# A change to a kernel

A Trainium2 kernel in raw Bass. Each change is traced through the code before it is run; then its result is given, and at the end why.

## The inputs

From the reference program:

~~~python
D_MODEL = 1024
BATCH = 1
SEQ = 512
DEPTH = 2
GRID_W = 64
CTX_LEN = 256
N_MIXERS = 4
Q_BLOCK = 128
ROPE_BASE = 10000.0
EPS = 1e-6
F32 = jnp.float32
MLA_HEADS = 16
MLA_Q_RANK = 384
MLA_KV_RANK = 256
MLA_NOPE = 64
MLA_ROPE = 32
MLA_V = 64
MLA_WIDTH = MLA_HEADS * MLA_V
GLA_HEADS = 4
GLA_DK = D_MODEL // 2
GLA_DV = D_MODEL
GLA_GATE_RANK = 16
GLA_GATE_NORM = 16.0
GLA_CHUNK = 64
GQA_HEADS = 16
GQA_KV_HEADS = 4
GQA_HEAD_DIM = 64
GQA_WIDTH = GQA_HEADS * GQA_HEAD_DIM
SSD_INNER = 2 * D_MODEL
SSD_HEAD_DIM = 64
SSD_HEADS = SSD_INNER // SSD_HEAD_DIM
SSD_GROUPS = 4
SSD_STATE = 128
SSD_CONV = 5
SSD_CHUNK = 64
SSD_XBC = SSD_INNER + 2 * SSD_GROUPS * SSD_STATE
N_EVEN = (DEPTH + 1) // 2
N_ODD = DEPTH // 2
SSM_WIDTH = D_MODEL // 4
SSM_GROUP = 16
SSM_GROUPS = SSM_WIDTH // SSM_GROUP
SSM_STATE = 64
GMLP_WIDTH = D_MODEL - SSM_WIDTH
GMLP_HEAD = 128
GMLP_HEADS = GMLP_WIDTH // GMLP_HEAD
CHUNK = 128
EVEN_IN = SSM_WIDTH + 2 * GMLP_WIDTH
CONV_WIDTH = 3
D_FF = 2816
def setup_inputs(seed=0):
    out = dict(first_inputs(seed))
    for name, value in second_inputs(seed + 1).items():
        if name != "x":
            out[name + "_2"] = value
    return out
def setup_inputs(seed=0):
    import zlib
    import numpy as np
    out = dict(_drawn_inputs(seed))
    spreads = {}
    factors = {'mla_q_norm': 8.0,
     'mla_kv_norm': 8.0,
     'gla_b_gf': 4.978,
     'gla_b_gb': 5.019,
     'gla_o_norm': 3.257,
     's5_b_glu_2': 31.568}
    for name, (base, spread) in spreads.items():
        noise = np.random.default_rng([zlib.crc32(name.encode()), seed]).standard_normal(out[name].shape)
        drawn = base * np.exp(spread * noise) if base else spread * noise
        out[name] = __import__('jax').numpy.asarray(drawn.astype(out[name].dtype))
    for name, factor in factors.items():
        out[name] = (out[name] * factor).astype(out[name].dtype)
    return out
~~~

## The kernel

This version passes the check below. Parts that the changes do not touch are left out, as marked.

~~~python
from contextlib import ExitStack
import numpy as np
import concourse.bass as bass
from concourse import mybir
D, T, TC = 1024, 512, 256
N = T + TC
P = 128
KD = D // P
TX, TCX, TN = T // P, TC // P, N // P
H, NOPE, ROPE, HV = 16, 64, 32, 64
QR, KVR = 384, 256
GH, GK, GV = 4, 128, 256
# ... lines 13 to 22 left out
AHEAD = 7
# ... lines 24 to 47 left out
SAT, _at = {}, 0
for _n, _w in SPLITS:
    SAT[_n] = _at
# ... lines 51 to 53 left out
PAIRS = H // 2
UNITS = [(2 * p + i, q) for p in range(PAIRS) for q in range(TN) for i in range(2)]
NU = len(UNITS)
# ... lines 57 to 65 left out
class Plan:
    def __init__(self):
        self.index, self.free, self.first, self.count = {}, [], [], []
        self.split, self.units, self.ada = [], [], 0
        self.last = {}
        self.slot, self.before, self.in_slot, self.turn = [], [], {}, 0
        def tile(key, free, weights=(), again=None, slots=None):
            self.index[key] = n = len(self.free)
            self.free.append(free)
            slot = (slots or range(BANKS2))[self.turn % len(slots or range(BANKS2))]
            self.turn += 1
            self.slot.append(slot)
            self.before.append(self.in_slot.get(slot))
            self.in_slot[slot] = n
            start = len(self.split)
            if again is not None:
                start, weights_n = self.first[self.index[again]], self.count[self.index[again]]
            else:
                weights_n = len(weights)
                for w in weights:
                    if len(self.split) % UT == 0:
                        self.units.append(("split", len(self.split) // UT))
                    self.split.append(w)
            self.first.append(start)
            self.count.append(weights_n)
            for i in range(start, start + weights_n):
                self.last[("split", i // UT)] = len(self.free) - 1
        def ada(layer, j, slots=None):
            for half in range(2):
                self.units.append(("raw", self.ada))
                self.last[("raw", self.ada)] = len(self.free)
                self.ada += 1
            tile(("ada", layer, j), [("arow", 12 * layer + j + 1)], slots=slots)
        def ada_t(layer, j, slots=None):
            tile(("adaT", layer, j), [("mod", 12 * layer + j + 1)], slots=slots)
        def ktiles(name, m, k=KD):
            return [(name, i, m) for i in range(k)]
        def norm(name):
            tile(("ss", name), [("n_rs", 2 * NI[name] + 1)])
        for j in range(8):
            ada(0, j)
            if j:
                ada_t(0, j - 1)
        ada_t(0, 7)
        norm("n0")
        for m in range(5):
            tile(("c", m), [("craw", m + 1)], ktiles("win0", m))
        for m in range(8):
            tile(("gate0", m), [("gate0", m + 1)], ktiles("win0", 6 + m))
            if m == 1:
# ... lines 116 to 126 stand in the diff
        vt = [("uv", k, m) for k in range(2) for m in range(8)]
        for t in range(TN):
            tile(("v", t), [("v", t + 1)], vt, None if t == 0 else ("v", 0))
# ... lines 130 to 136 stand in the diff
        for u in range(NU):
            p, q, i = u // (2 * TN), u // 2 % TN, u % 2
            if u + 2 < NU:
                score(u + 2)
            if i == 0 and u:
# ... lines 142 to 155 stand in the diff
        norm("n1")
        tile("r", [("gr", 1)], ktiles("gr", 0))
        def decay(h, d):
            tile((("gf", "gb")[d], h), [("g_min", 2 * h + d + 1), ("g_log", 6 * h + 3 * d + 1)])
        tile(("gq", 0), [("gq", 1)], ktiles("gin", 0))
        decay(0, 0)
        decay(0, 1)
        for h in range(GH):
            tile(("gk", h), [("gk", h + 1)], ktiles("gin", 4 + h))
            w = [("gin", k, 8 + 2 * h + m) for k in range(KD) for m in range(2)]
            for l in range(8):
                for t in here(GV_AT, l):
                    tile(("gv", h, t), [("gv", 3 * h + t + 1)], w, None if t == 0 else ("gv", h, 0))
                for m in here(GG_AT, l):
                    tile(("gg", h, m), [("gg", 2 * h + m + 1)], ktiles("gin", 16 + 2 * h + m))
                tile(("lev", h, l), [("lev", 8 * h + l + 1)])
            if h + 1 < GH:
                tile(("gq", h + 1), [("gq", h + 2)], ktiles("gin", h + 1))
# ... lines 174 to 231 left out
        self.first_use = {}
# ... lines 233 to 235 left out
PLAN = Plan()
class Serial:
    def __init__(self, engine, sem, own):
        self.engine, self.sem, self.own, self.counts = engine, sem, own, {}
    def __call__(self, instruction, name=None):
# ... lines 241 to 244 left out
def hf_of(j):
    return SAT[f"act{j // (2 * FH)}{j // FH % 2}"] + j % FH + 1
def build(nc, a):
    fp32, fp22 = mybir.dt.float32, mybir.dt.float32r
    ALU, ACT, AX = mybir.AluOpType, mybir.ActivationFunctionType, mybir.AxisListType
    plan = PLAN
    ctx = ExitStack()
    sems = {}
    def sem(name):
        if name not in sems:
            sems[name] = ctx.enter_context(nc.semaphore("s_" + name))
        return sems[name]
    def sb(name, shape, dt=fp32):
        return ctx.enter_context(nc.sbuf_tensor(name, [P] + shape, dt))
    def place(at, name, shape, dt=fp32):
        scope = ExitStack()
        if at:
            scope.enter_context(nc.sbuf_tensor(f"before_{name}", [P, at], fp32))
        t = scope.enter_context(nc.sbuf_tensor(name, [P] + shape, dt))
        scope.close()
# ... lines 265 to 270 stand in the diff
        vec = sb("vec", [NV])
        ident, ones = sb("ident", [P]), sb("ones", [2 * P])
        hf = sb("hf", [2, N])
        sq = sb("sq", [3, N])
        acc, rstd = sb("acc", [N]), sb("rstd", [N])
        small2 = sb("small2", [2])
        eps1 = sb("eps1", [2])
        mod = sb("mod", [2, 48])
# ... lines 279 to 285 stand in the diff
        Olo = place(2560, "Olo", [KD, N], fp22)
        Chi, Clo = place(20992, "Chi", [5, N], fp22), place(24832, "Clo", [5, N], fp22)
        craw = place(28672, "craw", [5, N])
        cnd = place(34848, "cnd", [KD, 32])
        Q, K = (place(28672 + 3072 * i, n, [2, 2, N]) for i, n in enumerate(["Q", "K"]))
        Pr, PT, arow = sq, hf, rstd
        small = place(34816, "small", [3, 8])
        Ahi, Alo = place(20992, "Ahi", [KD, N], fp22), place(27136, "Alo", [KD, N], fp22)
        gR, masks = place(33280, "gR", [N]), place(34048, "masks", [8, P])
        ghi, glo = place(2048, "ghi", [KD, T], fp22), place(6144, "glo", [KD, T], fp22)
        wg = place(10240, "wg", [2, 512])
        gv, S = place(11264, "gv", [TN, GV]), place(12800, "S", [2, 4, GV])
        ex = place(14848, "ex", [2, 2, T])
        gk, bF, nB = (place(16896 + N * i, n, [N]) for i, n in enumerate(["gk", "bF", "nB"]))
        kT = place(19200, "kT", [N])
        gG = place(19968, "gG", [2, T])
        gq, At, Am = (place(T * i, n, [T]) for i, n in enumerate(["gq", "At", "Am"]))
        edge = place(3 * T, "edge", [20])
        Fhi, Flo = place(0, "Fhi", [FH, T], fp22), place(5632, "Flo", [FH, T], fp22)
        cv = place(11264, "cv", [3, 2, T])
        tmp = place(33280, "tmp", [2, 2 * T])
# ... lines 307 to 326 left out
        def _(sy):
            ns = {}
            for c, (kind, i) in enumerate(plan.units):
                if c >= RAW:
# ... lines 331 to 333 left out
                    else:
                        sy.wait_ge(sem("psum"), plan.last[(was, j)] + 1)
# ... lines 336 to 341 left out
        def _(pe):
            at = [0]
            def tile(key):
                n = plan.index[key]
                assert n == at[0], (key, n, at[0])
                at[0] += 1
                if plan.before[n] is not None:
                    for name, value in plan.free[plan.before[n]]:
                        pe.wait_ge(sem(name), value)
                return PS[plan.slot[n]]
            def done(last):
                last.then_inc(sem("psum"), 1)
# ... lines 354 to 366 left out
            def linear(key, hi, lo, k_at, ready, cols, offset=0, ks=None, col0=0):
                ps = PS[plan.slot[plan.index[key]]]
                ks = ks or list(range(plan.count[plan.index[key]]))
                for i, k in enumerate(ks):
                    if ready is not None:
                        pe.wait_ge(sem("lo"), ready + i)
# ... lines 373 to 385 left out
            def ada(layer, j):
                ps = tile(("ada", layer, j))
                for m in range(2):
                    n = 24 * layer + 2 * j + m
                    c = plan.unit_at[("raw", n)]
                    pe.wait_ge(sem(f"ld{c % RAW}"), 16 * (c // RAW + 1))
                    for k in range(KD):
                        g = 32 * (k % 4)
                        last = nc.tensor.matmul(ps[g:g + 32, m * P:(m + 1) * P], cnd[:, k, :],
                                                raw[:, c % RAW, k * P:(k + 1) * P], start=k < 4, stop=k >= 4)
                done(last)
            def ada_t(layer, j):
                ps = tile(("adaT", layer, j))
                pe.wait_ge(sem("arow"), 12 * layer + j + 1)
                for m in range(2):
                    last = nc.tensor.matmul(ps[:, 2 * m:2 * m + 2], arow[:, (2 * (j % 2) + m) * P:(2 * (j % 2) + m + 1) * P], sel[:, :],
                                            start=True, stop=True)
                done(last)
            BOTH, XO = [(0, T), (T, N)], [(0, T)]
            pe.wait_ge(sem("cnd"), 1)
# ... lines 406 to 412 stand in the diff
            pe.wait_ge(sem("ones"), 2)
            norm("n0")
            for m in range(5):
                tile(("c", m))
                done(linear(("c", m), Hhi, Hlo, 0, SAT["n0"] + 1, BOTH))
            for m in range(8):
# ... lines 419 to 422 left out
                if m == 3:
                    norm("ckv")
            tile("kr")
            done(linear("kr", Hhi, Hlo, 0, None, BOTH))
            def queries0(h):
                tile(("Q", h))
                done(linear(("Q", h), Chi, Clo, 0, None, BOTH))
            def keys0(p):
                tile(("K", p))
                done(linear(("K", p), Chi, Clo, 3, None, BOTH))
            pe.wait_ge(sem("lo"), SAT["ckv"] + 2)
            queries0(0)
            queries0(1)
            keys0(0)
            for t in range(TN):
# ... lines 438 to 443 left out
                done(last)
            def score(u):
                h, q = UNITS[u]
# ... lines 447 to 461 stand in the diff
                pe.wait_ge(sem("pta"), TN * p + q + 1)
                pe.wait_ge(sem("ptb"), TN * p + q + 1)
                keys = unit_keys(q)
                for n, t in enumerate(keys):
                    for i in range(2):
                        h = 2 * p + i
                        last = nc.tensor.matmul(ps[64 * i:64 * i + 64, 0:P], V[:, t, h * HV:(h + 1) * HV],
                                                PT[:, i, n * P:(n + 1) * P], start=n == 0, stop=n == len(keys) - 1)
                done(last)
            pe.wait_ge(sem("v"), TN)
            more = [(0, j) for j in range(8, 12)] + [(1, j) for j in range(12)]
            score(0)
            score(1)
            for u in range(NU):
                p, q, i = u // (2 * TN), u // 2 % TN, u % 2
                if u + 2 < NU:
                    score(u + 2)
                if i == 0 and u:
                    out(*divmod(u // 2 - 1, TN))
                ps = tile(("PT", u))
                pe.wait_ge(sem("pn"), u + 1)
                for n in range(len(unit_keys(q))):
# ... lines 484 to 497 stand in the diff
                for k in range(KD):
                    pe.wait_ge(sem("ol"), k + 1)
                    w = tuple(weights(("l0", m), k))
                    for c0, c1 in BOTH:
                        last = product(ps[:, c0:c1], w, (Ohi[:, k, c0:c1], Olo[:, k, c0:c1]), k == 0, k == KD - 1)
# ... lines 503 to 505 left out
            done(linear("r", Ahi, Alo, 0, SAT["n1"] + 1, BOTH))
# ... lines 507 to 509 left out
            def decay(h, d):
# ... lines 511 to 513 left out
                for c0, c1 in BOTH:
                    last = nc.tensor.matmul(ps[:, c0:c1], wg[0:32, d, h * P:(h + 1) * P], gR[0:32, c0:c1],
# ... lines 516 to 638 left out
            def ffn(l):
                norm(f"ffn{l}")
                for f in range(2):
# ... lines 642 to 647 left out
                    for m in range(8):
                        tile(("dn", l, f, m))
                        done(linear(("dn", l, f, m), Fhi, Flo, 0, SAT[f"act{l}{f}"] + 1, XO))
            ffn(0)
            norm("mix1")
            for m in range(8):
                tile(("ch", m))
                for part in range(2):
                    last = linear(("ch", m), Ahi, Alo, 0, SAT["mix1"] + 1, XO, offset=KD * part,
# ... lines 657 to 660 left out
            for m in range(8):
                tile(("od", m))
                done(linear(("od", m), Fhi, Flo, 0, SAT["od"] + 1, XO))
            ffn(1)
            norm("f2")
            assert at[0] == len(plan.free)
        @block.scalar
        def _(ac):
# ... lines 669 to 675 stand in the diff
            ac.dma_start(CX[:, :, :], a["ctxT"]).then_inc(sem("cl"), 16)
            nc.scalar.preload_act_table_set(LOG_EXP)
            do = Serial(ac, sem, "act")
            converted = [0]
            def convert(n):
                while converted[0] < plan.nsplit:
                    s = converted[0]
                    if s >= CONV and plan.last[("split", s - CONV)] > n:
                        break
# ... lines 685 to 691 stand in the diff
                        ac.wait_ge(sem("psum"), plan.last[("split", s - CONV)] + 1)
                    nc.scalar.activation(whi[:, s % CONV, :], raw[:, c % RAW, :], ACT.Copy).then_inc(sem("whi"), 1)
                    converted[0] += 1
                    split_at.append(n)
            def psum(key):
                n = plan.index[key]
                convert(n - 1)
                ac.wait_ge(sem("psum"), n + 1)
                if key[0] in EAGER:
                    convert(n)
                return PS[plan.slot[n]]
            def act(out, in_, f, bias=None, scale=1.0, sem_name=None, accum=None):
                kw = {} if accum is None else {"accum_out": accum}
                if bias is not None:
                    kw["bias"] = bias
                do(nc.scalar.activation(out, in_, f, scale=scale, **kw), sem_name)
            def squares(name, tiles, waits):
                i = NI[name]
                for k in range(NORMS[i][1]):
                    g = NK[i] + k
                    if g >= 3:
                        g3 = g - 3
                        j = max(x for x in range(len(NORMS)) if NK[x] <= g3)
                        ac.wait_ge(sem("n_acc"), NA[j] + max(1, g3 - NK[j]))
                    for name_, value in waits(k):
                        ac.wait_ge(sem(name_), value)
                    for src, c0, c1 in tiles(k):
                        act(sq[:, g % 3, c0:c1], src, ACT.Square, sem_name="n_sq")
            def root(name):
# ... lines 721 to 724 left out
                if i:
                    ac.wait_ge(sem("n_use"), i)
                act(rstd[:, 0:n], ps[:, 0:n], ACT.Ln, eps1[:, 0:1], 1.0 / width, "n_rs")
                act(rstd[:, 0:n], rstd[:, 0:n], ACT.Exp, None, -0.5, "n_rs")
            split = [0]
            def high(dst):
# ... lines 731 to 737 stand in the diff
            ac.wait_ge(sem("xl"), 16)
            ac.wait_ge(sem("cl"), 16)
            both = lambda k: [(X[:, k, :], 0, T), (CX[:, k, :], T, N)]
            only = lambda k: [(X[:, k, :], 0, T)]
# ... lines 742 to 745 left out
            for m in range(5):
                ps = psum(("c", m))
                act(craw[:, m, :], ps[:, 0:N], ACT.Copy, sem_name="craw")
            squares("cq", lambda k: [(craw[:, k, :], 0, N)], lambda k: [])
            squares("ckv", lambda k: [(craw[:, 3 + k, :], 0, N)], lambda k: [])
            for m in range(8):
                ps = psum(("gate0", m))
                act(gate0[:, m, :], ps[:, 0:N], ACT.Silu, sem_name="gate0")
# ... lines 754 to 756 left out
                    root("cq")
                    for k in range(3):
                        high(Chi[:, k, :])
                if m == 3:
# ... lines 761 to 775 stand in the diff
            for t in range(TN):
                ps = psum(("v", t))
                act(V[:, t, :], ps[:, :], ACT.Copy, sem_name="v")
            nc.scalar.preload_act_table_set(LOG_EXP)
            def softmax(u):
                n = P * len(unit_keys(UNITS[u][1]))
                ps = psum(("S", u))
                if u >= 3:
                    ac.wait_ge(sem("psum"), plan.index[("PT", u - 3)] + 1)
                ac.wait_ge(sem("mx"), u + 1)
                act(Pr[:, u % 3, 0:n], ps[:, 0:n], ACT.Exp, small[:, 0, u % 8:u % 8 + 1], 1.0, "p",
                    small[:, 1, u % 8:u % 8 + 1])
            def normalise(u):
                ac.wait_ge(sem("rc"), u + 1)
                n = P * len(unit_keys(UNITS[u][1]))
                act(Pr[:, u % 3, 0:n], Pr[:, u % 3, 0:n], ACT.Copy, None, small[:, 2, u % 8:u % 8 + 1], "pn")
            def pair_high(p):
                ac.wait_ge(sem("og"), TN * p + TN)
                act(Ohi[:, p, :], gate0[:, p, :], ACT.Copy, sem_name="oh")
            softmax(0)
            softmax(1)
# ... lines 797 to 809 stand in the diff
                        pair_high(p - 1)
            pair_high(PAIRS - 1)
            for m in range(8):
                psum(("l0", m))
            squares("n1", both, lambda k: [("resid", k + 1), ("residc", k + 1)])
            ac.dma_start(wg[0:32, :, :], a["wg"]).then_inc(sem("glc"), 16)
            ac.dma_start(masks[:, :, :], a["masks"]).then_inc(sem("glc"), 16)
# ... lines 817 to 820 left out
            act(gR[0:32, :], ps[0:32, 0:N], ACT.Copy, sem_name="gr")
            def queries(h):
                ps = psum(("gq", h))
                act(gq[:, :], ps[:, 0:T], ACT.Copy, None, float(GK) ** -0.5, "gq")
            def level(h, l):
                ac.wait_ge(sem("le"), 28 * h + 4 * l)
# ... lines 827 to 836 left out
            for h in range(GH):
                ps = psum(("gk", h))
                act(gk[:, :], ps[:, 0:N], ACT.Copy, sem_name="gk")
                for l in range(8):
                    for t in here(GV_AT, l):
                        ps = psum(("gv", h, t))
                        act(gv[:, 2 * t:2 * t + 2, :], ps[:, 0:T].rearrange("p (i v) -> p i v", i=2), ACT.Copy, sem_name="gv")
                    for m in here(GG_AT, l):
                        ps = psum(("gg", h, m))
                        act(gG[:, m, :], ps[:, 0:T], ACT.Copy, sem_name="gg")
                    if l < 7:
                        level(h, l + 1)
                ac.wait_ge(sem("edge"), 4 * h + 4)
                act(edge[:, 10:20], edge[:, 0:10], ACT.Exp, sem_name="kx")
# ... lines 851 to 857 left out
                act(kT[:, :], ps[:, 0:N], ACT.Copy, sem_name="kT")
# ... lines 859 to 861 left out
                act(decayed_kT[1], ps[:, 0:N], ACT.Copy, sem_name="kT")
                act(gG[:, :, :], gG[:, :, :], ACT.Silu, sem_name="gs")
                if h + 1 < GH:
                    ac.wait_ge(sem("qd"), 2 * h + 2)
                    queries(h + 1)
                for m in range(2):
                    ps = psum(("go", h, m))
                    act(ex[:, 1, m, :], ps[:, 0:T], ACT.Copy, sem_name="go")
# ... lines 870 to 878 left out
            for t, n in [(lB, "lB"), (lC, "lC"), (glw, "glw")]:
                ac.dma_start(t[tuple([slice(None)] * len(t.shape))], a[n]).then_inc(sem("s5c"), 16)
            ac.wait_ge(sem("sp_a"), 1)
            act(sp[:, 1, :], v_("log_dt", 0, 8), ACT.Exp, sem_name="sp_b")
            ac.wait_ge(sem("sp_a"), 2)
            act(sp[:, 3, :], sp[:, 2, :], ACT.Exp, sem_name="sp_b")
            ac.wait_ge(sem("sp_a"), 3)
            act(sp[:, 7, :], sp[:, 6, :], ACT.Sin, sem_name="sp_b")
            act(sp[:, 8, :], sp[:, 9, :], ACT.Sin, sem_name="sp_b")
# ... lines 888 to 891 left out
            for t, n in [(gmw, "gmw"), (bs, "bs")]:
                ac.dma_start(t[tuple([slice(None)] * len(t.shape))], a[n]).then_inc(sem("evc"), 16)
# ... lines 894 to 898 left out
            for m in range(2):
                ps = psum(("su", m))
                act(U[:, m, :], ps[:, 0:T], ACT.Copy, sem_name="su")
            for w in range(3):
# ... lines 903 to 905 left out
                act(mV[:, :, w * 256:(w + 1) * 256], ps[:, :].rearrange("p (t v) -> p t v", t=TX),
                    ACT.Gelu_apprx_tanh, sem_name="mv")
# ... lines 908 to 912 left out
            for m in range(GM):
                ps = psum(("mu", m))
                act(mU[:, m, :], ps[:, 0:T], ACT.Gelu_apprx_tanh, sem_name="mu")
# ... lines 916 to 918 left out
            for c in range(2):
                psum(("sy", c))
                ac.wait_ge(sem("sy"), c + 1)
                act(U[:, c, :], U[:, c, :], ACT.Gelu_apprx_tanh, sem_name="y2")
# ... lines 923 to 929 left out
            def ffn(l, before):
# ... lines 931 to 934 left out
                for f in range(2):
                    for r in range(FH + 2):
                        if r < FH:
                            ps = psum(("up", l, f, r))
                            j = (2 * l + f) * FH + r
                            if j >= 3:
                                ac.wait_ge(sem("hf"), hf_of(j - 3))
# ... lines 942 to 945 left out
                        if 1 <= r <= FH:
                            j = (2 * l + f) * FH + r - 1
                            ac.wait_ge(sem("conv"), 4 * j + 4)
                            act(tmp[:, j % 2, 0:T], cv[:, j % 3, 0, :], ACT.Silu, sem_name="se")
# ... lines 950 to 958 left out
            for r in range(10):
                if r < 8:
                    ps = psum(("ch", r))
                    if r >= 3:
                        ac.wait_ge(sem("hf"), SAT["od"] + r - 2)
                    act(cv[:, r % 3, 0, :], ps[:, 0:T], ACT.Copy, sem_name="oc")
                if 1 <= r <= 8:
                    m = r - 1
                    ac.wait_ge(sem("ch"), m + 1)
# ... lines 968 to 976 left out
        def _(po):
            def add(h, l):
                po.wait_ge(sem("lev"), 8 * h + l + 1)
                nc.gpsimd.tensor_tensor(At[:, :], At[:, :], Am[:, :], ALU.add).then_inc(sem("ladd"), 1)
                po.wait_ge(sem("ladd"), 7 * h + l)
            def turn_back(j):
                po.wait_ge(sem("scan"), 1)
# ... lines 984 to 986 left out
                for out, x, y, op in [(rc, re, cs, ALU.mult), (rs, re, sn, ALU.mult), (ic, im, cs, ALU.mult),
                                      (is_, im, sn, ALU.mult), (re, rc, is_, ALU.subtract), (im, ic, rs, ALU.add)]:
                    last = nc.gpsimd.tensor_tensor(out, x, y, op)
                    if out is not im:
                        turned[0] += 1
                        last.then_inc(sem("turn"), 1)
                        po.wait_ge(sem("turn"), turned[0])
                last.then_inc(sem("shp"), 1)
            def pair_low(p):
                po.wait_ge(sem("oh"), p + 1)
# ... lines 997 to 1013 stand in the diff
            for s in range(plan.nsplit):
                if not back and split_at[s] > plan.index[("mg", 1)]:
                    back = True
# ... lines 1017 to 1019 left out
                while sums and sums[0][0] < split_at[s]:
                    add(*sums.pop(0)[1:])
                po.wait_ge(sem("whi"), s + 1)
                nc.gpsimd.tensor_tensor(wlo[:, s % CONV, :], raw[:, plan.unit_at[("split", s)] % RAW, :],
                                        whi[:, s % CONV, :].bitcast(fp32), ALU.subtract).then_inc(sem("wlo"), 1)
                if not masked and s * UT >= plan.first[plan.index[("mv", 0)]]:
                    masked = True
                    po.wait_ge(sem("evc"), 16 * 2)
# ... lines 1028 to 1031 left out
        def _(ve):
            do = Serial(ve, sem, "dve")
            TTi, TSi, STTi = nc.vector.tensor_tensor, nc.vector.tensor_scalar, nc.vector.scalar_tensor_tensor
            def tt(out, x, y, op, s=None):
                do(TTi(out, x, y, op), s)
            def ts(out, x, s1, s2, op0, op1=None, s=None):
                do(TSi(out, x, s1, s2, op0, op1) if op1 is not None else TSi(out, x, s1, None, op0), s)
            def stt(out, x, sc, y, op0, op1, s=None):
                do(STTi(out, x, sc, y, op0, op1), s)
            def psum(key):
                ve.wait_ge(sem("psum"), plan.index[key] + 1)
                return PS[plan.slot[plan.index[key]]]
            ADD, SUB, MUL, MAX, MIN = ALU.add, ALU.subtract, ALU.mult, ALU.max, ALU.min
            nsq = [0]
            def sums(name):
# ... lines 1047 to 1049 left out
                if i:
                    ve.wait_ge(sem("psum"), plan.index[("ss", NORMS[i - 1][0])] + 1)
                for k in range(1, k_):
                    ve.wait_ge(sem("n_sq"), nsq[0] + per * (k + 1))
# ... lines 1054 to 1058 left out
            def low():
                dst, i = waiting.pop(0)
                hi, lo = dst
                ve.wait_ge(sem("hi"), i + 1)
# ... lines 1063 to 1067 left out
            def queued(hi, lo):
                waiting.append(((hi, lo), made[0]))
                made[0] += 1
            def flush():
                while waiting:
                    low()
            def apply(name, src, gain, hi, lo, n, extra=None):
                i = NI[name]
                ve.wait_ge(sem("n_rs"), 2 * i + 2)
# ... lines 1077 to 1086 left out
            def modulated(name, layer, hi, lo):
                i = NI[name]
                ve.wait_ge(sem("n_rs"), 2 * i + 2)
                for k in range(KD):
                    b = to_split(N)
                    for c, (src, s) in enumerate([(X, slice(0, T)), (CX, slice(T, N))]):
                        tt(b[:, s], src[:, k, :], rstd[:, s], MUL)
                        ts(b[:, s], b[:, s], sc1[:, layer, 2 * k + c:2 * k + c + 1], mod[:, layer, 2 * k + c:2 * k + c + 1],
                           MUL, ADD, s="hf" if c else None)
                    queued(hi[:, k, :], lo[:, k, :])
                flush()
                ts(small2[:, 0:1], eps1[:, 0:1], 1.0, None, MUL, s="n_use")
            def ada(layer, j):
                ps = psum(("ada", layer, j))
                do(nc.vector.tensor_copy(arow[:, 2 * (j % 2) * P:(2 * (j % 2) + 2) * P], ps[:, 0:2 * P]), "arow")
            def ada_t(layer, j):
                ps = psum(("adaT", layer, j))
                tt(mod[:, layer, 4 * j:4 * j + 4], ps[:, 0:4], v_(f"ada_b{layer}", 4 * j, 4), ADD, "mod")
            def scales(layer):
                stt(sc1[:, layer, :], mod[:, layer, 16:32], 1.0, v_(f"norm_g{layer}", 0, 16), ADD, MUL)
# ... lines 1107 to 1113 stand in the diff
                if j:
                    ada_t(0, j - 1)
            ada_t(0, 7)
            scales(0)
            modulated("n0", 0, Hhi, Hlo)
            ve.wait_ge(sem("craw"), 5)
            sums("cq")
            apply("cq", lambda k: craw[:, k, :], lambda k: v_("q_g", k), lambda k: Chi[:, k, :],
                  lambda k: Clo[:, k, :], N)
            sums("ckv")
            apply("ckv", lambda k: craw[:, 3 + k, :], lambda k: v_("kv_g", k), lambda k: Chi[:, 3 + k, :],
                  lambda k: Clo[:, 3 + k, :], N)
# ... lines 1126 to 1146 stand in the diff
                do(nc.vector.tensor_reduce(small[:, 0, u % 8:u % 8 + 1], ps[:, 0:n], AX.X, MAX, negate=True), "mx")
            def inverse(u):
                ve.wait_ge(sem("p"), u + 1)
                do(nc.vector.reciprocal(small[:, 2, u % 8:u % 8 + 1], small[:, 1, u % 8:u % 8 + 1]), "rc")
            def out(p, q):
                ps = psum(("O", p, q))
                g = gate0[:, p, q * P:(q + 1) * P]
                ve.wait_ge(sem("gate0"), p + 1)
                tt(g, ps[:, 0:P], g, MUL, "og")
# ... lines 1156 to 1161 stand in the diff
            for u in range(NU):
                p, q, i = u // (2 * TN), u // 2 % TN, u % 2
                if u + 1 < NU:
                    inverse(u + 1)
                if u + 2 < NU:
                    row_max(u + 2)
                if i == 0:
                    if u:
                        out(*divmod(u // 2 - 1, TN))
                n = P * len(unit_keys(q))
# ... lines 1172 to 1183 stand in the diff
                ps = psum(key)
                if gate is None:
                    tt(X[:, m, :], ps[:, 0:T], X[:, m, :], ADD, n_sem)
                else:
                    stt(X[:, m, :], ps[:, 0:T], gate, X[:, m, :], MUL, ADD, n_sem)
            for m in range(8):
                resid(("l0", m), m, mod[:, 0, 32 + 2 * m:33 + 2 * m])
                ps = psum(("l0", m))
                stt(CX[:, m, :], ps[:, T:N], mod[:, 0, 33 + 2 * m:34 + 2 * m], CX[:, m, :], MUL, ADD, "residc")
            sums("n1")
            modulated("n1", 1, Ahi, Alo)
            def decay(h, d):
                ps = psum((("gf", "gb")[d], h))
                b = (bF, nB)[d]
                ve.wait_ge(sem("g_log"), 6 * h + 3 * d + 1)
                ts(b[:, :], ps[:, 0:N], v_(("b_gf", "b_gb")[d], h), 0.0, ADD, MIN, s="g_min")
                ve.wait_ge(sem("g_log"), 6 * h + 3 * d + 3)
# ... lines 1201 to 1212 left out
            for h in range(GH):
                ve.wait_ge(sem("kx"), 11 * h) if h else None
# ... lines 1215 to 1231 left out
                def masked(l):
# ... lines 1233 to 1235 left out
                    dst = (Am if l else At)[:, :].rearrange("p (c t) -> p c t", c=4)
                    if l and h + l > 1:
                        ve.wait_ge(sem("ladd"), 7 * h + l - 1)
                    tt(dst, src, m, MUL, "lev")
                ve.wait_ge(sem("glc"), 32)
                exponents(1)
                masked(0)
                ve.wait_ge(sem("gk"), h + 1)
                for l in range(1, 8):
# ... lines 1245 to 1248 left out
                    ve.wait_ge(sem("lx"), 7 * h + l)
# ... lines 1250 to 1254 left out
                for d in range(2):
                    ve.wait_ge(sem("kx"), 11 * h + 6 + 5 * d)
                    e = ex[:, d, :, :].rearrange("p a t -> p (a t)")
                    tt(e[:, 0:N], e[:, 0:N], gk[:, :], MUL, "kd")
                for j in range(2):
                    ve.wait_ge(sem("qx"), 2 * h + j + 1)
# ... lines 1261 to 1277 left out
                ve.wait_ge(sem("gs"), h + 1)
# ... lines 1279 to 1284 left out
            ve.wait_ge(sem("s5c"), 16 * 3)
            lr, li = col(0), v_("lam_im", 0, 8)
            ts(lr, v_("lam_re", 0, 8), -1e-4, None, MIN, s="sp_a")
            ve.wait_ge(sem("sp_b"), 1)
# ... lines 1289 to 1293 left out
            c1, c2 = 6.28125, float(np.float32(2.0 * np.pi - 6.28125))
# ... lines 1295 to 1303 left out
            ve.wait_ge(sem("sp_b"), 4)
# ... lines 1305 to 1352 left out
            ve.wait_ge(sem("n_rs"), 2 * NI["f1"] + 2)
# ... lines 1354 to 1376 left out
            for c in range(TX):
# ... lines 1378 to 1380 left out
                if c == 1:
                    ve.wait_ge(sem("mv_rs"), 1)
# ... lines 1383 to 1399 left out
            for m in range(GM):
# ... lines 1401 to 1403 left out
                ve.wait_ge(sem("mu"), m + 1)
# ... lines 1405 to 1411 left out
            for c in range(2):
                ve.wait_ge(sem("glu"), c + 1)
# ... lines 1414 to 1420 left out
            def ffn(l):
# ... lines 1422 to 1424 left out
                for f in range(2):
                    for r_ in range(FH + 1):
                        if r_ < FH:
                            ps = psum(("up", l, f, r_))
                            j = (2 * l + f) * FH + r_
                            for part in range(2):
                                ve.wait_ge(sem("ca"), 2 * j + part + 1)
# ... lines 1432 to 1436 left out
                        if r_:
                            j = (2 * l + f) * FH + r_ - 1
                            ve.wait_ge(sem("se"), j + 1)
# ... lines 1440 to 1450 left out
            for r_ in range(9):
                if r_ < 8:
                    ps = psum(("ch", r_))
                    ve.wait_ge(sem("oc"), r_ + 1)
                    tt(cv[:, r_ % 3, 1, :], cv[:, r_ % 3, 0, :], ps[:, T:2 * T], MUL, "ch")
                if r_:
                    m = r_ - 1
                    ve.wait_ge(sem("oa"), m + 1)
# ... lines 1459 to 1470 left out
            ve.wait_ge(sem("n_rs"), 2 * NI["f2"] + 2)
# ... lines 1472 to 1475 left out
def _matrices(w):
# ... lines 1477 to 1479 left out
    kr = wi[:, QR + KVR:QR + KVR + ROPE]
    m["win0"] = np.concatenate([wi[:, :QR + KVR], _swap(kr), kr, kr, _swap(kr), wi[:, QR + KVR + ROPE:]], 1)
    uq = w["mla_w_uq"][0].reshape(QR, PAIRS, 2, NOPE + ROPE)
# ... lines 1483 to 1499 left out
def _arrays(w):
# ... lines 1501 to 1511 left out
    parts = {
        "cond": np.stack([_columns(w["c"][0]), _columns(w["c_ctx"])], 2).reshape(P, 16),
# ... lines 1514 to 1522 left out
        "log_dt": _columns(np.repeat(w["s5_log_dt_2"][0], 64)),
# ... lines 1524 to 1529 left out
    vec = np.concatenate([parts[n] for n, _ in VECS], 1)
    assert vec.shape == (P, NV)
    t = np.arange(T)
# ... lines 1533 to 1541 stand in the diff
    masks = np.zeros((P, 8, P), np.float32)
    masks[:, 0] = 2.0 * (i[:, None] == i[None, :])
    for l, b in enumerate(LEVELS):
        masks[:, l + 1] = (i[:, None] // (2 * b) == i[None, :] // (2 * b)) & (i[:, None] // b != i[None, :] // b)
    lB, lC = np.zeros((P, 2, 2, P), np.float32), np.zeros((P, 2, SG, 32), np.float32)
    for j in range(SG):
        for g in range(2):
            for r, (b, c) in enumerate([("s5_b_re_2", "s5_c_re_2"), ("s5_b_im_2", "s5_c_im_2")]):
# ... lines 1550 to 1552 left out
    sel = (np.arange(P)[:, None] % 32 == np.arange(2)[None, :]).astype(np.float32)
    eps1 = np.zeros((P, 2), np.float32)
    eps1[:, 0], eps1[:, 1] = EPS, 1.0
    return {
        "units": units.reshape(len(PLAN.units), P, UT * P), "vec": vec, "rope": rope, "eps1": eps1, "sel": sel,
        "ident": np.eye(P, dtype=np.float32), "wg": wg, "masks": masks, "lB": lB, "lC": lC,
# ... lines 1559 to 1575 left out
~~~

## The check

Each version is built for the chip and then run in the instruction-level simulator with its race detector on. The run must end, and the outputs must be finite and agree with the reference within bounds. A version can fail by a data race, a semaphore race, a deadlock, NaN or inf, wrong values, a read of memory that it has not written, or a refusal by the build. The simulator fills memory that was never written with NaN and refuses most reads of bytes that still belong to an earlier tile.

## Change 1, to the kernel above

~~~diff
--- before.py
+++ after.py
@@ -116,11 +116,11 @@
                 norm("cq")
             if m == 3:
                 norm("ckv")
-        tile("kr", [("kr", 6)], ktiles("win0", 5))
+        tile("kr", [("kr", 9)], ktiles("win0", 5))
         def queries0(h, slots=None):
-            tile(("Q", h), [("q_raw", h + 1)], [("uq", k, h) for k in range(3)], slots=slots)
+            tile(("Q", h), [("q_nope", h + 1), ("q_rope", h + 1)], [("uq", k, h) for k in range(3)], slots=slots)
         def keys0(p, slots=None):
-            tile(("K", p), [("k_nope", 2 * p + 2)], [("uk", k, p) for k in range(2)], slots=slots)
+            tile(("K", p), [("k_even", p + 1), ("k_odd", p + 1)], [("uk", k, p) for k in range(2)], slots=slots)
         queries0(0)
         queries0(1)
         keys0(0)
@@ -130,7 +130,7 @@
         def score(u):
             tile(("S", u), [("p", u + 1)], slots=[u % 2])
         def out(p, q):
-            tile(("O", p, q), [("og", TN * p + q + 1)], slots=[2])
+            tile(("O", p, q), [("og", TN * p + q + 1)], slots=[4 + q % 2])
         more = [(0, j) for j in range(8, 12)] + [(1, j) for j in range(12)]
         score(0)
         score(1)
@@ -142,14 +142,14 @@
                 out(*divmod(u // 2 - 1, TN))
             tile(("PT", u), [(("pta", "ptb")[i], u // 2 + 1)], slots=[3 - i])
             if i:
-                if q < 2 and p + 1 < PAIRS:
-                    queries0(2 * p + 2 + q, [3])
+                if q in (1, 3) and p + 1 < PAIRS:
+                    queries0(2 * p + 2 + q // 2, [3])
                 if q == 2 and p + 1 < PAIRS:
                     keys0(p + 1, [3])
-                if q in (2, 4):
-                    ada(*more[2 * p + (q - 2) // 2], slots=[3])
-                if q in (3, 5):
-                    ada_t(*more[2 * p + (q - 3) // 2], slots=[3])
+                if q in (0, 4):
+                    ada(*more[2 * p + q // 4], slots=[3])
+                if q in (2, 5):
+                    ada_t(*more[2 * p + q // 4], slots=[3])
         out(PAIRS - 1, TN - 1)
         for m in range(8):
             tile(("l0", m), [("residc", m + 1)], ktiles("wout0", m))
@@ -265,6 +265,7 @@
         return t
     with ctx:
         PS = [ctx.enter_context(nc.psum_tensor(f"ps{i}", [P, 1024], fp32)) for i in range(BANKS2)]
+        PS += [PS[i][:, 768:1024] for i in range(2)]
         raw = sb("raw", [RAW, UT * P])
         whi, wlo = sb("whi", [CONV, UT * P], fp22), sb("wlo", [CONV, UT * P], fp22)
         X = sb("X", [KD, T])
@@ -279,7 +280,6 @@
         sc1 = sb("sc1", [2, 16])
         sel = sb("sel", [2])
         CX = place(0, "CX", [KD, TC])
-        rope = place(2048, "rope", [T])
         gate0 = place(2560, "gate0", [KD, N])
         Hhi, Hlo = place(8704, "Hhi", [KD, N], fp22), place(14848, "Hlo", [KD, N], fp22)
         V, Ohi = place(8704, "V", [TN, D]), place(14848, "Ohi", [KD, N], fp22)
@@ -406,7 +406,7 @@
             for j in range(8):
                 ada(0, j)
                 if j == 0:
-                    pe.wait_ge(sem("consts"), 16 * 5)
+                    pe.wait_ge(sem("consts"), 16 * 4)
                 else:
                     ada_t(0, j - 1)
             ada_t(0, 7)
@@ -447,15 +447,14 @@
                 p, i = divmod(h, 2)
                 ps = tile(("S", u))
                 if q == 0:
-                    pe.wait_ge(sem("q_rope"), 3 * h + 3)
-                    pe.wait_ge(sem("k_nope"), h + 1)
-                    pe.wait_ge(sem("kr"), 12)
-                    pe.wait_ge(sem("kz"), 1)
-                rows = slice(0, 128 if i else 96)
+                    pe.wait_ge(sem("q_nope"), h + 1)
+                    pe.wait_ge(sem("q_rope"), h + 1)
+                    pe.wait_ge(sem(("k_even", "k_odd")[i]), p + 1)
+                    pe.wait_ge(sem("kr"), 14)
                 for c0, c1 in (BOTH if q < TX else [(T, N)]):
                     o0 = c0 if q < TX else 0
-                    last = nc.tensor.matmul(ps[:, o0:o0 + c1 - c0], Q[rows, p % 2, i, q * P:(q + 1) * P],
-                                            K[rows, p % 2, i, c0:c1], start=True, stop=True)
+                    last = nc.tensor.matmul(ps[:, o0:o0 + c1 - c0], Q[:, p % 2, i, q * P:(q + 1) * P],
+                                            K[:, p % 2, i, c0:c1], start=True, stop=True)
                 done(last)
             def out(p, q):
                 ps = tile(("O", p, q))
@@ -484,14 +483,14 @@
                     last = nc.tensor.transpose(ps[:, n * P:(n + 1) * P], Pr[:, u % 3, n * P:(n + 1) * P], ident[:, :])
                 done(last)
                 if i:
-                    if q < 2 and p + 1 < PAIRS:
-                        queries0(2 * p + 2 + q)
+                    if q in (1, 3) and p + 1 < PAIRS:
+                        queries0(2 * p + 2 + q // 2)
                     if q == 2 and p + 1 < PAIRS:
                         keys0(p + 1)
-                    if q in (2, 4):
-                        ada(*more[2 * p + (q - 2) // 2])
-                    if q in (3, 5):
-                        ada_t(*more[2 * p + (q - 3) // 2])
+                    if q in (0, 4):
+                        ada(*more[2 * p + q // 4])
+                    if q in (2, 5):
+                        ada_t(*more[2 * p + q // 4])
             out(PAIRS - 1, TN - 1)
             for m in range(8):
                 ps = tile(("l0", m))
@@ -669,7 +668,6 @@
             for name in ("vec", "ident"):
                 t = {"vec": vec, "ident": ident}[name]
                 ac.dma_start(t[:, :], a[name]).then_inc(sem("consts"), 16)
-            ac.dma_start(rope[:, :], a["rope"]).then_inc(sem("consts"), 16)
             ac.dma_start(eps1[:, :], a["eps1"]).then_inc(sem("consts"), 16)
             ac.dma_start(sel[:, :], a["sel"]).then_inc(sem("consts"), 16)
             ac.dma_start(X[:, :, :], a["xT"]).then_inc(sem("xl"), 16)
@@ -685,7 +683,8 @@
                     c = plan.unit_at[("split", s)]
                     if plan.load_after[c] > n:
                         break
-                    if plan.first_use[s] > n + AHEAD:
+                    attention = plan.index[("S", 0)] <= n < plan.index[("l0", 0)]
+                    if plan.first_use[s] > n + (24 if attention else AHEAD):
                         break
                     ac.wait_ge(sem(f"ld{c % RAW}"), 16 * (c // RAW + 1))
                     if s >= CONV:
@@ -731,7 +730,7 @@
                 ac.wait_ge(sem("hf"), split[0] + 1)
                 act(dst, hf[:, split[0] % 2, 0:dst.shape[-1]], ACT.Copy, sem_name="hi")
                 split[0] += 1
-            ac.wait_ge(sem("consts"), 80)
+            ac.wait_ge(sem("consts"), 64)
             ac.wait_ge(sem("cz"), 1)
             act(cnd[:, :, 0:2], v_("cond", 0, 16).rearrange("p (k c) -> p k c", c=2), ACT.Silu, sem_name="cnd")
             nc.scalar.preload_act_table_set(LOG_EXP)
@@ -761,15 +760,16 @@
                     root("ckv")
                     for k in range(2):
                         high(Chi[:, 3 + k, :])
+            ac.dma_start(acc[:, :], a["rope"]).then_inc(sem("rope"), 16)
             psum("kr")
             sc = float(NOPE + ROPE) ** -0.5
             def queries0(h):
                 ps = psum(("Q", h))
-                act(Q[:, h // 2 % 2, h % 2, :], ps[:, 0:N], ACT.Copy, sem_name="q_raw")
+                r = (slice(0, 64), slice(64, 128))[h % 2]
+                act(Q[r, h // 2 % 2, h % 2, :], ps[r, 0:N], ACT.Copy, sem_name="q_nope")
             def keys0(p):
                 ps = psum(("K", p))
-                for i, r in enumerate([slice(0, 64), slice(64, 128)]):
-                    act(K[r, p % 2, i, :], ps[r, 0:N], ACT.Copy, None, sc, "k_nope")
+                act(K[0:64, p % 2, 0, :], ps[0:64, 0:N], ACT.Copy, None, sc, "k_even")
             queries0(0)
             queries0(1)
             keys0(0)
@@ -797,13 +797,13 @@
             normalise(0)
             for u in range(NU):
                 p, q, i = u // (2 * TN), u // 2 % TN, u % 2
+                if u + 1 < NU:
+                    normalise(u + 1)
                 if u + 2 < NU:
                     softmax(u + 2)
-                if u + 1 < NU:
-                    normalise(u + 1)
                 if i:
-                    if q < 2 and p + 1 < PAIRS:
-                        queries0(2 * p + 2 + q)
+                    if q in (1, 3) and p + 1 < PAIRS:
+                        queries0(2 * p + 2 + q // 2)
                     if q == 2 and p + 1 < PAIRS:
                         keys0(p + 1)
                     if q == 1 and p:
@@ -997,17 +997,10 @@
                 nc.gpsimd.tensor_tensor(Olo[:, p, :], gate0[:, p, :], Ohi[:, p, :].bitcast(fp32),
                                         ALU.subtract).then_inc(sem("ol"), 1)
             def before_split(n):
-                while attended[0] < NU and plan.index[("S", attended[0])] <= n:
-                    u = attended[0]
-                    if u == 0:
-                        po.wait_ge(sem("lo"), SAT["ckv"] + 2)
-                        nc.gpsimd.memset(K[0:32, :, 1, :], 0.0).then_inc(sem("kz"), 1)
-                    if u // (2 * TN) and u % (2 * TN) == 5:
-                        pair_low(u // (2 * TN) - 1)
-                    attended[0] += 1
-                    if attended[0] == NU:
-                        pair_low(PAIRS - 1)
-            attended = [0]
+                while lowered[0] < PAIRS and n >= plan.index[("PT", 12 * lowered[0] + 16) if lowered[0] < PAIRS - 1 else ("O", PAIRS - 1, TN - 1)]:
+                    pair_low(lowered[0])
+                    lowered[0] += 1
+            lowered = [0]
             turned = [0]
             sums = [(plan.index[("lev", h, l)], h, l) for h in range(GH) for l in range(1, 8)]
             masked = back = False
@@ -1107,7 +1100,7 @@
             do(nc.vector.memset(cnd[:, :, :], 0.0), "cz")
             do(nc.vector.memset(ones[:, :], 1.0), "ones")
             do(nc.vector.memset(small2[:, :], 0.0), "ones")
-            ve.wait_ge(sem("consts"), 80)
+            ve.wait_ge(sem("consts"), 64)
             sums("n0")
             for j in range(8):
                 ada(0, j)
@@ -1126,21 +1119,22 @@
             ROWS = [(slice(64, 96), slice(96, 128)), (slice(32, 64), slice(0, 32))]
             sc = float(NOPE + ROPE) ** -0.5
             ps = psum("kr")
+            ve.wait_ge(sem("rope"), 16)
             for i, (r, r2) in enumerate(ROWS):
-                tt(K[r, 0, i, 0:T], ps[r, 0:T], rope[r, :], MUL, "kr")
-                tt(acc[r, 0:T], ps[r2, 0:T], rope[r2, :], MUL, "kr")
-                do(nc.vector.tensor_copy(K[r, 0, i, T:N], ps[r, T:N]), "kr")
-            for i, (r, r2) in enumerate(ROWS):
-                tt(K[r, 0, i, 0:T], K[r, 0, i, 0:T], acc[r, 0:T], ADD, "kr")
-                ts(K[r, 0, i, :], K[r, 0, i, :], sc, None, MUL, s="kr")
-                do(nc.vector.tensor_copy(K[r, 1, i, :], K[r, 0, i, :]), "kr")
+                k = K[r, 0, i, :]
+                tt(k, ps[r, 0:N], acc[r, :], MUL, "kr")
+                tt(K[r, 1, i, :], ps[r2, 0:N], acc[r2, :], MUL, "kr")
+                tt(k, k, K[r, 1, i, :], ADD, "kr")
+                ts(k, k, sc, None, MUL, s="kr")
+                for dst in (K[r, 1, i, :], K[r2, 0, i, :], K[r2, 1, i, :]):
+                    do(nc.vector.tensor_copy(dst, k), "kr")
             def q_rope(h):
-                ve.wait_ge(sem("q_raw"), h + 1)
-                r, r2 = ROWS[h % 2]
-                q = Q[:, h // 2 % 2, h % 2, :]
-                tt(acc[r, 0:T], q[r2, 0:T], rope[r2, :], MUL, "q_rope")
-                tt(q[r, 0:T], q[r, 0:T], rope[r, :], MUL, "q_rope")
-                tt(q[r, 0:T], q[r, 0:T], acc[r, 0:T], ADD, "q_rope")
+                ps = psum(("Q", h))
+                r = (slice(64, 128), slice(0, 64))[h % 2]
+                tt(Q[r, h // 2 % 2, h % 2, :], ps[r, 0:N], acc[r, :], MUL, "q_rope")
+            def k_odd(p):
+                ps = psum(("K", p))
+                ts(K[64:128, p % 2, 1, :], ps[64:128, 0:N], sc, None, MUL, s="k_odd")
             def row_max(u):
                 n = P * len(unit_keys(UNITS[u][1]))
                 ps = psum(("S", u))
@@ -1156,6 +1150,7 @@
             more = [(0, j) for j in range(8, 12)] + [(1, j) for j in range(12)]
             q_rope(0)
             q_rope(1)
+            k_odd(0)
             row_max(0)
             row_max(1)
             inverse(0)
@@ -1172,12 +1167,14 @@
                 ps = psum(("PT", u))
                 do(nc.vector.tensor_copy(PT[:, i, 0:n], ps[:, 0:n]), ("pta", "ptb")[i])
                 if i:
-                    if q < 2 and p + 1 < PAIRS:
-                        q_rope(2 * p + 2 + q)
-                    if q in (2, 4):
-                        ada(*more[2 * p + (q - 2) // 2])
-                    if q in (3, 5):
-                        ada_t(*more[2 * p + (q - 3) // 2])
+                    if q in (1, 3) and p + 1 < PAIRS:
+                        q_rope(2 * p + 2 + q // 2)
+                    if q == 2 and p + 1 < PAIRS:
+                        k_odd(p + 1)
+                    if q in (0, 4):
+                        ada(*more[2 * p + q // 4])
+                    if q in (2, 5):
+                        ada_t(*more[2 * p + q // 4])
             out(PAIRS - 1, TN - 1)
             scales(1)
             def resid(key, m, gate=None, n_sem="resid"):
@@ -1533,9 +1530,10 @@
     inv = np.float32(10000.0) ** (-np.arange(8, dtype=np.float32) / np.float32(8))
     ang = [(pos.astype(np.float32)[None, :] * inv[:, None]).astype(np.float32) for pos in (t // 64, t % 64)]
     cos, sin = [np.cos(x) for x in ang], [np.sin(x) for x in ang]
-    rope = np.zeros((P, T), np.float32)
-    rope[64:96] = rope[32:64] = np.concatenate([cos[0], cos[0], cos[1], cos[1]])
-    rope[96:128] = rope[0:32] = np.concatenate([-sin[0], sin[0], -sin[1], sin[1]])
+    rope = np.zeros((P, N), np.float32)
+    rope[32:96, T:N] = 1.0
+    rope[64:96, 0:T] = rope[32:64, 0:T] = np.concatenate([cos[0], cos[0], cos[1], cos[1]])
+    rope[96:128, 0:T] = rope[0:32, 0:T] = np.concatenate([-sin[0], sin[0], -sin[1], sin[1]])
     wg = np.zeros((32, 2, 512), np.float32)
     wg[0:16, 0], wg[16:32, 1] = w["gla_w_gf"][0], w["gla_w_gb"][0]
     i = np.arange(P)
~~~

### Trace

1. The diff, hunk by hunk.
- Plan `kr`, `Q`, `K`: the free lists become `kr` 9, `q_nope`/`q_rope` h+1, `k_even`/`k_odd` p+1.
- Plan `out`: O tiles go to slots `4 + q % 2`.
- Plan loop: `queries0` at q 1, 3, repeated on PE, ACT and DVE (there `q_rope`); `ada` at q 0, 4 and `ada_t` at q 2, 5, repeated on PE and DVE.
- `PS` gains columns 768:1024 of PS[0] and PS[1].
- The `rope` tile and its DMA go; `consts` waits drop to 64.
- PE `score`: new waits, all 128 rows of Q and K, `kz` dropped.
- ACT `convert`: lookahead 24 during attention.
- ACT: the rope table is sent by DMA into `acc`; Q is copied by halves; `k_even`; `normalise` runs before `softmax`.
- Pool: the K memset goes; `pair_low` is retimed.
- DVE: a new `kr` block; `q_rope` and `k_odd` read PSUM.
- Host: `rope` becomes [128, 768].

2. `consts`. Four DMAs remain (vec, ident, eps1, sel), total 64. PE waits 16·4, ACT and DVE wait 64. All three want the full count.

3. Slots 4 and 5. Each `PS` tile is 1024 fp32, two banks: columns 0:512 and 512:1024. A score tile for q < 4 writes 0:512 and 512:768 of PS[u % 2]. O(p, q) writes `ps[64*i:64*i+64, 0:P]` of slot 4 + q % 2, which is columns 768:896 of PS[q % 2], in the second bank, over all four quadrants. The plan's `in_slot` treats 4 and 0 as separate slots, so no free wait links O with a score tile. Do two engines meet in that bank?

4. Trip u = 2 (p 0, q 1, i 0) on PE. The order is `score(4)` into slot 0, then `out(0, 0)` into slot 4, the second bank of PS[0].
- O(0,0) has no predecessor in slot 4. Its printed waits are `pta >= 1` and `ptb >= 1`, which DVE raised in trips 0 and 1.
- DVE in trip 2 runs `inverse(3)`, then `row_max(4)`: `psum(("S", 4))`, then `tensor_reduce(..., ps[:, 0:n], ...)`. S(4) has q = 2, and its matmuls cover both `BOTH` ranges; with n = 768 the read includes 512:768. `unit_keys` is left out.
- `row_max(4)` waits only for S(4)'s `psum` count. The O(0,0) matmuls follow S(4) directly and wait for nothing from `mx` or `p`.
So a TensorE write and a VectorE read fall on one bank and quadrant with nothing between them. The Trainium skill, "PSUM — Partial Sum Buffer", states that two engines on one bank × quadrant collide even on disjoint columns, and that guards go by bank. This is a bank conflict.

5. The same trip, second pair. DVE's `out(0, 0)` reads `ps[:, 0:P]` of slot 4 after `psum(("O",0,0))`. ACT's `softmax(4)` waits `mx >= 5`, raised by `row_max(4)`, the DVE instruction just ahead of `out`, then reads PS[0][:, 0:768]. No `og` wait stands in `softmax`, and `out` has no wait for `p >= 5`. Both reads are released at nearly the same moment on one bank.
Middle trip u = 4: `score(5)` was issued in trip 3 into slot 1; `out(0, 1)` writes slot 5 while `softmax(5)` may still read PS[1], since O waits only `pta`/`ptb >= 2`. The last trips have q 4, 5, whose scores use columns 0:256, the first bank, and there no conflict arises. The passing code used slot 2, ordered through `in_slot` with the PT tiles.

6. Q and K tiles (slot 3 for those planned in the loop). ACT `queries0(h)` reads `ps[r, 0:N]`, and DVE `q_rope(h)` reads the other 64 partitions after the same `psum` count. For h = 0 ACT takes 0:64 and DVE 64:128; for h = 1 the reverse. These are different quadrants, which that same page counts as independent. `keys0` (0:64) and `k_odd` (64:128) split likewise. The free lists name both readers, one increment each, h+1 and p+1.

7. The DMA into `acc`. It is issued on ACT after `root("ckv")` and the `high` calls. The last reader of `acc` under the old use is the `ss` tile of `ckv` on PE; the body of `norm` and the first lines of `root` are left out. DVE waits `rope >= 16` before `acc[r, :]`. The next write, `sums("n1")`, follows all `q_rope` calls on DVE. The table is [128, 768] and fully written, with zeros in the sine rows of columns 512:768.

8. `kr` counts. Each row group has 4 operations and 3 copies: 7 each, 14 in all, matching `wait_ge(sem("kr"), 14)`. PSUM reads are numbers 1, 2, 8 and 9, so the free value 9 covers the last. Operands: `tt(k, k, K[r, 1, i, :], ADD)` has both SBUF inputs at `r`. The PSUM products pair `ps[r2]` with `acc[r2]` and write 32 partitions at `r`, as before. `Serial` is left out.

9. Who writes all 128 rows before `score`? K for i = 0: rows 0:64 by `k_even`, 64:96 and 96:128 by the `kr` block in both buffers. For i = 1: rows 64:128 by `k_odd`, 32:64 and 0:32 by the block. The removed memset and `kz` wait are therefore unneeded. Q: one half by ACT, the other by DVE, both awaited at q = 0. The product becomes q·cos·k + swap(q)·sin·k, the rotated dot product; context columns use 1 and 0. Values agree.

10. Reuse of Q and K buffers. Q(2) is planned after PT(3) and writes buffer 1; Q(4), after PT(15), overwrites buffer 0, last read by S(11), a matmul earlier in PE order whose `psum` count lies below the one awaited. Closed by `psum(("Q", h))`.

11. `ada` indices. p = 0 gives `more[0]` at q 0 and 2, `more[1]` at q 4 and 5; p = 7 gives 14 and 15. Each `ada_t` follows its `ada`, and plan, PE and DVE agree.

12. Deadlock from the new timing? PE's `score(2)` in trip 0 needs `p >= 1`, done before the loop. S(12) is issued in trip 10 and needs `q_nope >= 3` and `k_even >= 2`, raised in trips 3 and 5. `normalise(u+1)` needs `rc >= u+2`, from `inverse(u+1)`, which needs `p >= u+2`, raised one trip earlier. `pair_low(0)` comes at PT(16), and `pair_high(0)` on ACT in trip 15. A `convert` wait on `psum` is bounded by n, so the longer lookahead waits for no later tile. The Pool call site is left out. The printed lines form no cycle.

13. Weighing. Counts, row coverage and values hold. The fault of steps 4 and 5 needs no special schedule: the first O tile shares the second bank of PS[0] with score tile S(4), and neither the TensorE write against the VectorE read nor the two reads are ordered by any semaphore. It arrives in trip 2 of the attention loop, before any later effect of `start=True` on the bank's bits. The half-tile readers of step 6 and the `acc` DMA of step 7 come earlier, but show no fault in the printed lines. The forecast is a data race, reported as a PSUM bank conflict.

Verdict before the run: it fails with a data race (chance of passing: 17 in 100).

### Result

The version failed with a data race.

~~~text
PsumBankConflict: PSUM bank conflict (core 0): DVE READ(ps0) and the earlier PE WRITE(ps0) both use PSUM bank 1, partitions 0-31, and nothing orders them: the earlier instruction is PE instruction #989 and engine DVE is only synchronized with PE instructions through #980.
Prior Instruction I-1804 :  PE Matmult out=[dt.float32@ps0_set+768:[[1024, 64], [1, 128]]] in=[dt.float32@hf_set+512:[[1536, 128], [1, 128]], dt.float32@V_set+4096:[[6144, 128], [1, 64]]] start_tensor_calc=False stop_tensor_calc=False tile_size=(128, 64) tile_position=(0, 0) 
Current Instruction I-17245 : DVE TensorReduce wait:S[s_psum]>=50 out=[dt.float32@small_set+4:[[24, 128], [1, 1]]] in=[dt.float32@ps0_set:[[1024, 128], [1, 768]]] op=AluOpType.max axis=AxisListType.X negate=True  update:S[s_mx]++1
Prior Instruction Traceback:
  File 
~~~

## Trying a fix

Step 4 found it: O(0,0) is the PE write at `ps0_set+768`, `row_max(4)` the DVE read of 768 columns, both in bank 1. Slots 4 and 5 alias slots 0 and 1 unseen by `in_slot`. Slot 2 restores the `ptb` and `og` waits and cures step 5 too.

~~~diff
--- before.py
+++ after.py
@@ -131,5 +131,5 @@
             tile(("S", u), [("p", u + 1)], slots=[u % 2])
         def out(p, q):
-            tile(("O", p, q), [("og", TN * p + q + 1)], slots=[4 + q % 2])
+            tile(("O", p, q), [("og", TN * p + q + 1)], slots=[2])
         more = [(0, j) for j in range(8, 12)] + [(1, j) for j in range(12)]
         score(0)
@@ -266,5 +266,4 @@
     with ctx:
         PS = [ctx.enter_context(nc.psum_tensor(f"ps{i}", [P, 1024], fp32)) for i in range(BANKS2)]
-        PS += [PS[i][:, 768:1024] for i in range(2)]
         raw = sb("raw", [RAW, UT * P])
         whi, wlo = sb("whi", [CONV, UT * P], fp22), sb("wlo", [CONV, UT * P], fp22)
~~~

Each O tile follows the i = 1 PT tile in slot 2 and waits `ptb`; the next PT there waits `og`, which DVE raises before it copies that PT, so no cycle forms. Tile order and indices stay as they were. The remaining risk is a second fault behind the first: the half-tile readers, the `acc` DMA, the longer `convert` lookahead or the retimed `pair_low`. The printed lines show none. Chance of passing: 86 in 100.

The patched version passed the check.

The pass confirms that moving O to slot 2 removes the fault; no other fault showed, though the version was not run on a chip. It cures: O leaves the banks of PS[0] and PS[1] for slot 2, which no attention score tile uses, and `ptb` and `og` order it with the odd PT tiles there. It gives up O's own slots, so PT(u + 1) again waits for `og`. Keeping slots 4 and 5 would need a `p` wait before O and an `og` wait before the next score there. Dropping the unused views was not tested alone.

## Why change 1 failed

The rule stands in the message and in the Trainium skill, "PSUM — Partial Sum Buffer": two engines on one bank × quadrant need ordering even on disjoint columns. Before the change O shared slot 2 with the odd PT tiles, outside the score banks, and `in_slot` gave it their waits.

On a chip, an overlap raises `PSUM_COLLISION` and can return wrong reads (not run).

The trace in hindsight. Steps 3 and 4 decided it, and both hold. Step 4 took n = 768 with `unit_keys` left out; the read `[1, 768]` in the message confirms it. Steps 7, 8 and 12 rested on left-out lines (`norm`, `root`, `Serial`, the Pool call site). The patched version keeps those changes, and those of steps 6 and 9, so they pass the simulator's check; that settles nothing about the chip. The further conflicts of step 5, DVE `out` against ACT `softmax(4)` and O(0,1) against `softmax(5)`, follow from the code, but no run showed them; the patched version takes O out of those banks. Step 5's remark that no conflict arises in the trips with q 4, 5 holds only in the last pair. In trip u = 10 (q 5), `score(12)` is already q 0 of the next pair and fills 0:768 of PS[0], and `out(0, 4)` then writes the second bank of the same tile with no wait for `row_max(12)` or `softmax(12)`.

To carry over. When a change adds a PSUM slot as a column slice of an existing tile, convert the columns to banks (512 fp32 each) and check that every other engine's access to that bank and quadrant is ordered by a semaphore. A slot table keyed by slot number does not see the sharing.
